# A change to a kernel

A Trainium2 kernel in Tile. Each change is traced through the code before it is run; then its result is given, and at the end why.

## The inputs

From the reference program:

~~~python
D_MODEL = 1024
BATCH = 1
SEQ = 512
DEPTH = 1
DEC_BATCH = 8
DEC_SEQ = 8
PAST_LEN = 1024
PAGE_SIZE = 128
CHUNK = 128
A_WIDTH = D_MODEL
A_GROUPS = 8
A_GDIM = A_WIDTH // A_GROUPS
N_HEADS = 16
HEAD_DIM = 64
N_KV_HEADS = 4
Q_PER_KV = N_HEADS // N_KV_HEADS
WINDOW = 128
N_BUCKETS = 32
MAX_DISTANCE = 128
D_FF = -(-8 * D_MODEL // (3 * 256)) * 256
DEEPNORM_ALPHA = (2 * DEPTH) ** 0.25
DEEPNORM_BETA = (8 * DEPTH) ** -0.25
LN_EPS = 1e-5
NEG_INF = -1e30
O_U = 0
O_V = O_U + A_WIDTH
O_Q = O_V + A_WIDTH
O_K = O_Q + N_HEADS * HEAD_DIM
O_VV = O_K + N_KV_HEADS * HEAD_DIM
O_G = O_VV + N_KV_HEADS * HEAD_DIM
IN_WIDTH = O_G + 2 * D_MODEL
kernel_name = "hybrid_gmlp_swa_sink_decoder_step"
_drawn_inputs = setup_inputs
def setup_inputs(seed: int = 0) -> dict:
    key = jax.random.key(seed)
    ks = jax.random.split(key, 24)
    f32 = jnp.float32
    nrm = lambda k, shp, sc: jax.random.normal(k, shp, f32) * sc
    return {
        "x_prompt": nrm(ks[0], (BATCH, SEQ, D_MODEL), 1.0),
        "x_sample": nrm(ks[1], (DEC_BATCH, DEC_SEQ, D_MODEL), 1.0),
        "cache_swa_k": nrm(ks[2], (DEPTH, DEC_BATCH, WINDOW, N_KV_HEADS, HEAD_DIM), 1.0),
        "cache_swa_v": nrm(ks[3], (DEPTH, DEC_BATCH, WINDOW, N_KV_HEADS, HEAD_DIM), 1.0),
        "rel_bias": nrm(ks[4], (N_BUCKETS, N_HEADS), 0.5),
        "w_in": nrm(ks[5], (DEPTH, D_MODEL, IN_WIDTH), D_MODEL ** -0.5),
        "ln_v_g": 1.0 + nrm(ks[6], (DEPTH, A_WIDTH), 0.05),
        "ln_v_b": nrm(ks[7], (DEPTH, A_WIDTH), 0.02),
        "w_s": nrm(ks[8], (DEPTH, A_GROUPS, CHUNK, CHUNK), CHUNK ** -0.5),
        "b_s": 1.0 + nrm(ks[9], (DEPTH, A_GROUPS, CHUNK), 0.1),
        "sinks": nrm(ks[10], (DEPTH, N_HEADS), 0.5),
        "w_pa": nrm(ks[11], (DEPTH, A_WIDTH, D_MODEL), A_WIDTH ** -0.5),
        "w_pb": nrm(ks[12], (DEPTH, N_HEADS * HEAD_DIM, D_MODEL), (N_HEADS * HEAD_DIM) ** -0.5),
        "w_o": nrm(ks[13], (DEPTH, D_MODEL, D_MODEL), DEEPNORM_BETA * D_MODEL ** -0.5),
        "ln1_g": 1.0 + nrm(ks[14], (DEPTH, D_MODEL), 0.05),
        "ln1_b": nrm(ks[15], (DEPTH, D_MODEL), 0.02),
        "w_gate": nrm(ks[16], (DEPTH, D_MODEL, D_FF), D_MODEL ** -0.5),
        "w_up": nrm(ks[17], (DEPTH, D_MODEL, D_FF), D_MODEL ** -0.5),
        "w_down": nrm(ks[18], (DEPTH, D_FF, D_MODEL), DEEPNORM_BETA * D_FF ** -0.5),
        "ln2_g": 1.0 + nrm(ks[19], (DEPTH, D_MODEL), 0.05),
        "ln2_b": nrm(ks[20], (DEPTH, D_MODEL), 0.02),
    }
def setup_inputs(seed=0):
    import zlib
    import numpy as np
    out = dict(_drawn_inputs(seed))
    spreads = {}
    factors = {'ln_v_b': 2.873,
     'b_s': 3.162,
     'sinks': 27.002,
     'ln1_b': 2.772,
     'ln2_b': 2.951,
     'rel_bias': 3.268}
    for name, (base, spread) in spreads.items():
        noise = np.random.default_rng([zlib.crc32(name.encode()), seed]).standard_normal(out[name].shape)
        drawn = base * np.exp(spread * noise) if base else spread * noise
        out[name] = __import__('jax').numpy.asarray(drawn.astype(out[name].dtype))
    for name, factor in factors.items():
        out[name] = (out[name] * factor).astype(out[name].dtype)
    return out
~~~

## The kernel

This version passes the check below. Parts that the changes do not touch are left out, as marked.

~~~python
import math
from contextlib import ExitStack
import numpy as np
import concourse.bacc as bacc
import concourse.bass as bass
import concourse.tile as tile
from concourse import mybir
from concourse.bass_utils import run_bass_kernel_spmd
F32 = mybir.dt.float32
F32R = mybir.dt.float32r
I32 = mybir.dt.int32
AF = mybir.ActivationFunctionType
ALU = mybir.AluOpType
AX = mybir.AxisListType
P = 128
D = 1024
KC = D // P
NP = 512
NS = 64
NT = NP + NS
HB = NT // 2
NB = NP // P
H = 16
HD = 64
G = 4
DB = 8
DS = 8
W = 128
SK = W + DS
DFF = 2816
FC = DFF // P
# ... lines 32 to 34 left out
NBKT = 32
# ... lines 36 to 38 left out
    half = NBKT // 2
# ... lines 40 to 52 left out
    col = W + np.arange(DS * SK)
# ... lines 54 to 58 left out
HALVES = ((0, 0, HB), (1, HB, NT))
EARLY = ((0, 0, 2 * P), (1, 2 * P, NT))
class Builder:
    def __init__(self, ctx, tc, I, O):
        self.tc, self.nc, self.I, self.O = tc, tc.nc, I, O
        pool = lambda name, bufs, **k: ctx.enter_context(tc.tile_pool(name=name, bufs=bufs, **k))
        self.pk = pool("pk", 1)
        self.px = pool("px", 1)
        self.pc = pool("pc", 22)
        self.pr = pool("pr", 5)
        self.ps_ = pool("psg", 4)
        self.pt = pool("pt", 2)
        self.praw = pool("praw", 3)
        self.phi = pool("phi", 4)
        self.plo = pool("plo", 4)
# ... lines 74 to 79 stand in the diff
        return self.pr.tile([P] + shape, dt, tag="r", name=name)
    def SG(self, name):
        return self.ps_.tile([P, NT], F32, tag="sg", name=name)
    def PS(self, name):
        return self.pp.tile([P, 2, 512], F32, tag="ps", name=name)
    def bank(self, name):
        return self.pb.tile([P, 512], F32, tag="b", name=name)
    def ST(self, n, name):
        return self.pst.tile([P, n], F32, tag=name, name=name)
    def split(self, hi, lo, src):
        self.nc.scalar.copy(out=hi, in_=src)
        return self.nc.vector.tensor_tensor(out=lo, in0=src, in1=hi.bitcast(F32), op=ALU.subtract)
    def fetch(self, n, parts=1):
        while len(self.raws) <= min(n, self.I["wall"].shape[0] - 1):
            i = len(self.raws)
            raw = self.praw.tile([P, 1024], F32, tag="raw", name=f"raw{i}")
            for w in range(parts):
                s = slice(w * 1024 // parts, (w + 1) * 1024 // parts)
                self.nc.sync.dma_start(out=raw[:, s], in_=self.I["wall"][i][:, s])
            self.raws.append(raw)
    def convert(self, n, parts=1, roomy=()):
        while len(self.pieces) <= min(n, self.I["wall"].shape[0] - 1):
            i = len(self.pieces)
            self.fetch(i + 2)
            if i in roomy:
                hi, lo = (self.C([1024], F32R, f"{x}{i}") for x in ("hi", "lo"))
            else:
                hi = self.phi.tile([P, 1024], F32R, tag="hi", name=f"hi{i}")
                lo = self.plo.tile([P, 1024], F32R, tag="lo", name=f"lo{i}")
            for w in range(parts):
                s = slice(w * 1024 // parts, (w + 1) * 1024 // parts)
                self.last_split = self.split(hi[:, s], lo[:, s], self.raws[i][:, s])
            self.pieces.append((hi, lo))
    def unit(self, a, parts=1, ahead=1):
        n = self.unit_no
        self.unit_no += 1
        self.convert(n + ahead, parts)
        f = lambda t: t.rearrange("p (a b) -> p a b", a=a)
        return tuple(f(t) for t in self.pieces[n])
    def weight_group(self):
# ... lines 120 to 130 stand in the diff
            k = len(ops)
            hi = self.phi.tile([P, 1024], F32R, tag="hi", name=f"ghi{n}_{k}")
            lo = self.plo.tile([P, 1024], F32R, tag="lo", name=f"glo{n}_{k}")
            self.last_split = self.split(hi[:, :w], lo[:, :w], src[:, :w])
            for i, x in enumerate(names):
                ops[x] = tuple(q(y, i).rearrange("p (c m) -> p c m", c=4) for y in (hi, lo))
        sub = lambda e, out, x, y: e.tensor_tensor(out=out, in0=x, in1=y, op=ALU.subtract)
        def sums():
# ... lines 139 to 153 stand in the diff
            xh, xl = act(c)
            on = {} if first else {"skip_group_check": True}
            self.mm(out, wh[:, c], xh, first and c == 0, False, **on)
            self.mm(out, wh[:, c], xl, False, False, **on)
            self.mm(out, wl[:, c], xh, False, last and c == 3, **on)
    def mm(self, out, l, r, start, stop, **more):
        self.last_mm = self.nc.tensor.matmul(out, l, r, start=start, stop=stop, **more)
    def fm(self, ps, u, act, blocks=HALVES, ks=range(KC)):
        wh, wl = u
        for k in ks:
            xh, xl = act(k)
            for w, xs in ((wh, (xh, xl)), (wl, (xh,))):
                for b, t0, t1 in blocks:
                    for i, x in enumerate(xs):
                        self.mm(
                            (ps[b] if isinstance(ps, list) else ps[:, b])[:, : t1 - t0], w[:, k, :], x[:, t0:t1],
                            k == 0 and w is wh and i == 0, k == KC - 1 and w is wl,
                        )
    def tm(self, out, act, wh, wl, t, first, last):
        xh, xl, xs = act
        if t < NB:
            s = slice(t * P, (t + 1) * P)
            self.mm(out, xh[:, s], wh, first, False)
            self.mm(out, xh[:, s], wl, False, False)
            self.mm(out, xl[:, s], wh, False, last)
        else:
            self.mm(out, xs, wh, first, False)
            self.mm(out, xs, wl, False, last)
# ... lines 182 to 184 left out
    def stats(self, st, z, n, half):
        if half == 0:
            st = self.pst.tile([P, 12], F32, tag="lnst", name="lnst", bufs=6)
        self.nc.vector.bn_stats(
            out=st[:n, 6 * half : 6 * half + 6], in_=z[:n, 512 * half : 512 * half + 512])
        return st
    def layer_norm(self, st, z, n, g, b):
        nc = self.nc
        mv = self.ST(2, "lnmv")
        r = self.ST(1, "lnr")
        nc.vector.bn_aggr(out=mv[:n], in_=st[:n].rearrange("p (a b) -> p a b", a=2))
        self.rstd(mv, r, n)
        nc.vector.scalar_tensor_tensor(
            out=z[:n], in0=z[:n], scalar=mv[:n, 0:1], in1=g[:n], op0=ALU.subtract, op1=ALU.mult)
        nc.vector.scalar_tensor_tensor(
            out=z[:n], in0=z[:n], scalar=r[:n], in1=b[:n], op0=ALU.mult, op1=ALU.add)
    def bcast(self, dst, src):
        self.nc.sync.dma_start(out=dst, in_=src.to_broadcast([P, src.shape[-1]]))
    def build(self):
        psum = lambda name, bufs: self.tc.tile_pool(
            name=name, bufs=bufs, space=bass.MemoryType.PSUM, reuse_waits="tile")
# ... lines 206 to 217 stand in the diff
        nc = self.nc
        self.ident = self.pk.tile([P, P], F32, name="ident")
        ones = self.SG("ones")
        nc.gpsimd.memset(ones[:, :P], 1.0)
        nc.vector.memset(ones[:, P : P + 1], 1.0)
        nc.scalar.copy(out=ones[:, P + 1 : P + 2], in_=ones[:, P : P + 1])
        nc.gpsimd.affine_select(
            out=self.ident[:], in_=ones[:, :P], pattern=[[1, P]], compare_op=ALU.is_equal,
# ... lines 226 to 231 left out
        ps = self.bank("warm")
        for _ in range(10):
            self.mm(ps, z[:, :P], z[:], True, True)
    def load_x(self):
        nc, xT = self.nc, self.I["xT"]
# ... lines 237 to 239 left out
        self.fetch(0, parts=2)
# ... lines 241 to 247 left out
    def xact(self, k):
        return self.X[:, k, :NT], self.X[:, k, NT:]
# ... lines 250 to 301 left out
        nc.scalar.copy(out=self.kraw[:, c, :], in_=ps[:, 1, HB - 192 : HB])
# ... lines 303 to 322 left out
    def values(self, between):
# ... lines 324 to 328 left out
        for t in range(NB + 1):
# ... lines 330 to 344 left out
            else:
                nc.scalar.copy(out=vout[:NS, 256:512], in_=o[NS:])
                nc.vector.tensor_tensor(
                    out=self.avS[:NS], in0=o[:NS], in1=vout[:NS, 256:512], op=ALU.add)
                self.new_rows("swa_v_sample", self.avS)
    def new_rows(self, name, rows):
        o = self.O[name]
        for b in range(DB):
            self.nc.sync.dma_start(out=o[b, W - DS :], in_=rows[DS * b : DS * b + DS])
# ... lines 354 to 365 stand in the diff
        nc = self.nc
        q0 = n * P
        sc = self.PS(f"sc{g}_{n}")
        for r in range(4):
            q = self.qs[2 * g + r // 2][:, r % 2, q0 : q0 + P]
            s = slice(q0 - P if n else 0, q0 + P if n else 2 * P)
            o = sc[:, r // 2, 256 * (r % 2) : 256 * (r % 2) + 256]
            self.mm(o, q, self.kt[g][:, 0, s], True, False)
            self.mm(o, q, self.kt[g][:, 1, s], False, True)
# ... lines 375 to 387 left out
        st = self.ST(16, "att")
        nm, rs, es, rec = (st[:, 4 * i : 4 * i + 4] for i in range(4))
        nc.vector.tensor_reduce(out=nm, in_=sel, axis=AX.X, op=ALU.max, negate=True)
        sg = self.sinks[:, 4 * g : 4 * g + 4]
# ... lines 392 to 405 left out
        po = self.bank(f"pT{g}_{n}")
# ... lines 407 to 409 left out
        pt = self.R([2, 512], F32R, f"pt{g}_{n}")
# ... lines 411 to 423 left out
        po = self.bank(f"po{g}_{n}")
# ... lines 425 to 429 left out
        nc.scalar.copy(out=bot[:HD, :512], in_=po[HD:])
# ... lines 431 to 451 left out
    def sample_scores(self, kc):
        nc = self.nc
        S = self.C([DB, SK], F32, "samS")
# ... lines 455 to 466 left out
        st = self.ST(32, "satt")
# ... lines 468 to 474 left out
        nc.scalar.activation(out=es, in_=nm, func=AF.Exp, bias=self.sink_p[:, 0:1])
        nc.vector.tensor_tensor(out=rs, in0=rs, in1=es, op=ALU.add)
        nc.vector.reciprocal(out=rec, in_=rs)
        nc.vector.tensor_tensor(
            out=S[:], in0=S[:], in1=rec.unsqueeze(2).to_broadcast([P, DB, SK]), op=ALU.mult)
        return S
    def sample_turn(self, S):
        nc = self.nc
        f32c = lambda s, n: self.C(s, F32, n)
# ... lines 484 to 505 stand in the diff
            for b in range(DB):
                self.mm(o[:, b], vc[b // 4][:, b % 4, HD * g : HD * g + HD], pT[:, b, 32 * g : 32 * g + 32],
                        False, b == DB - 1)
        for g, o in enumerate(outs):
            for r in range(4):
                i = r % 2
                dst = self.yB[g][HD * i : HD * i + HD, r // 2, NP:].rearrange("p (b t) -> p b t", b=DB)
                src = o.rearrange("p b (r t) -> p b r t", r=4)[:, :, r]
# ... lines 514 to 517 left out
    def projections_and_attention(self):
        nc = self.nc
        self.X = self.px.tile([P, KC, 2 * NT], F32R, tag="x", name="X")
        self.XS = self.C([KC, P], F32R, "XS")
        misc = self.misc = self.C([1152], F32, "misc")
        self.kraw = misc[:, :384].rearrange("p (c t) -> p c t", c=2)
        self.Z = self.C([G, 4, 32], F32, "Z")
        self.kt, self.qs, self.u, self.T = [], {}, [], []
# ... lines 526 to 529 left out
        tiles = [self.PS(f"ps0_{c}") for c in range(2)]
# ... lines 531 to 553 left out
        self.yB = []
# ... lines 555 to 560 left out
        for i, (g, n) in enumerate(blocks):
# ... lines 562 to 573 left out
            waiting = g, n, turned
# ... lines 575 to 582 left out
        S, vc = self.sample
        turned = self.sample_turn(S)
        self.sample_rest = lambda: self.sample_values(vc, *turned)
    def run(self, gen):
        for _ in gen:
            pass
    def column_tile(self, kind, c):
        ps = self.PS(f"ps{kind}{c}")
        u = self.unit(KC)
        self.fm(ps, u, self.xact, ks=range(7))
        yield
        self.fm(ps, u, self.xact, ks=range(7, KC))
# ... lines 595 to 604 left out
    def small_tables(self):
        nc, misc = self.nc, self.misc
        self.cmask = misc[:, 384:512].bitcast(I32)
        one = self.SG("one")
# ... lines 609 to 617 left out
        self.bcast(self.sinks, self.I["sinks"])
        nc.sync.dma_start(out=self.sink_p[:, 0:1], in_=self.I["sinks_p"])
        nc.gpsimd.tensor_scalar_mul(self.nsinks, self.sinks, -1.0)
        nc.gpsimd.tensor_scalar_mul(self.sink_p[:, 1:2], self.sink_p[:, 0:1], -1.0)
        m = one[:, 256:264]
        nc.gpsimd.affine_select(
            out=m, in_=one[:, :DB], pattern=[[-DS, DB]], compare_op=ALU.is_ge, fill=0.0, base=0,
            channel_multiplier=1)
# ... lines 626 to 637 stand in the diff
        lnb = self.C([D], F32, "lnvb")
        self.bcast(lng[:], self.I["ln_v_g"])
        self.bcast(lnb[:], self.I["ln_v_b"])
        ws = self.C([8, P], F32, "ws")
        nc.sync.dma_start(out=ws[:], in_=self.I["wsT"])
        nc.gpsimd.affine_select(
            out=ws[:], in_=ws[:], pattern=[[0, 8], [1, P]], compare_op=ALU.is_ge, fill=0.0, base=0,
# ... lines 645 to 651 stand in the diff
                out=wd[DS * b : DS * b + DS, :, DS * b : DS * b + DS], in_=self.I["wsT"][:DS, :, :DS])
        nc.gpsimd.affine_select(
            out=wd[:NS], in_=wd[:NS], pattern=[[0, 8], [1, NS]], compare_op=ALU.is_ge, fill=0.0, base=0,
# ... lines 655 to 753 stand in the diff
        nc.scalar.copy(out=t[:, :NT], in_=src[:])
        nc.vector.tensor_tensor(
            out=t[:, NT + NS :], in0=src[:, :NP], in1=t[:, :NP].bitcast(F32), op=ALU.subtract)
        nc.vector.tensor_tensor(
            out=t[:, NT : NT + NS], in0=src[:, NP:], in1=t[:, NP:NT].bitcast(F32), op=ALU.subtract)
        return t
    def tmact(self, t):
        return t[:, :NP], t[:, NT + NS :], t[:, NP : NP + 2 * NS]
    def residual(self, t, z, acc, s):
        nc = self.nc
        if t < NB:
            return nc.vector.scalar_tensor_tensor(
                out=z[:, s], in0=z[:, s], scalar=ALPHA, in1=acc, op0=ALU.mult, op1=ALU.add)
        else:
            low = self.SG("low")
            nc.scalar.copy(out=low[:NS, :512], in_=acc[NS:])
            nc.vector.scalar_tensor_tensor(
                out=z[:NS, s], in0=z[:NS, s], scalar=ALPHA, in1=low[:NS, :512], op0=ALU.mult, op1=ALU.add)
            return nc.vector.tensor_tensor(out=z[:NS, s], in0=z[:NS, s], in1=acc[:NS], op=ALU.add)
    def output_projection(self):
        nc = self.nc
        lng = self.C([D], F32, "ln1g")
        lnb = self.C([D], F32, "ln1b")
# ... lines 777 to 782 left out
        self.x1T = self.px.tile([P, KC, 2 * NT], F32R, tag="x", name="x1T")
        self.x1raw = [[self.C([4 * HB], F32, f"x1raw{a}{c}") for c in range(2)] for a in range(2)]
        acc = self.accumulators("o0")
        for n in range(4):
            wh, wl = self.unit(2, ahead=int(n < 3))
            for t in range(NB + 1):
                for i in range(2):
                    k = 2 * n + i
                    self.tm(acc[t], self.tmact(self.m[k]), wh[:, i], wl[:, i], t, k == 0, k == KC - 1)
        st = [None] * (NB + 1)
        rows = [P] * NB + [NS]
        for t in range(NB + 1):
            self.residual(t, z[t], acc[t], slice(0, 512))
            st[t] = self.stats(None, z[t], rows[t], 0)
        n = self.unit_no
        self.convert(n + 6, roomy=range(n, n + 4))
        us = [self.unit(2) for _ in range(4)]
# ... lines 800 to 807 stand in the diff
            for c in range(2):
                src = pt[c][:, : 4 * n].rearrange("p (k t) -> p k t", k=4)
                for a in range(2):
                    t0, t1 = max(t * P, a * HB), min(t * P + n, a * HB + HB)
                    if t0 < t1:
                        nc.scalar.copy(
                            out=self.x1raw[a][c].rearrange("p (k t) -> p k t", k=4)[:, :, t0 - a * HB : t1 - a * HB],
                            in_=src[:, :, t0 - t * P : t1 - t * P])
                hi = self.x1T[:, 4 * c : 4 * c + 4, t * P : t * P + n]
                lo = self.x1T[:, 4 * c : 4 * c + 4, NT + t * P : NT + t * P + n]
# ... lines 818 to 828 stand in the diff
                    self.layer_norm(st[n], z[n], rows[n], lng, lnb)
            if i in (2, 3):
                turn(order[i - 2])
        self.turn = turn
        self.x1 = z
    def ffn(self):
        nc = self.nc
# ... lines 836 to 842 stand in the diff
        turns = [(2, (spare[0], spare[3])), (NB, (spare[1][:, :256], spare[1][:, 256:])),
                 (3, (spare[0], spare[2]))]
        for i in range(4):
            self.fm(ps[i], us[i], act, blocks=EARLY[:1])
            if i < 3:
                self.turn(*turns[i])
        for i in range(4):
            self.fm(ps[i], us[i], act, blocks=EARLY[1:])
            if i % 2:
                sg = self.SG(f"silu{i // 2}")
                for b, t0, t1 in EARLY:
# ... lines 854 to 875 stand in the diff
        tt = lambda e, out, x, y, op: e.tensor_tensor(out=out, in0=x, in1=y, op=op)
        tt(nc.vector, a22, a21, a22, ALU.add)
        tt(nc.gpsimd, a21, a11, a21, ALU.subtract)
        tt(nc.vector, a11, a22, a11, ALU.subtract)
        tt(nc.vector, a12, a12, a11, ALU.subtract)
        out = []
        for i, src in ((0, a22), (1, a11), (3, a12), (2, a21)):
            hi, lo = (self.C([4, HB], F32R, f"S{i}{x}") for x in "hl")
            f = lambda t: t.rearrange("p c t -> p (c t)")
# ... lines 885 to 939 stand in the diff
        self.bcast(lng[:, 0], self.I["ln2_g"])
        self.bcast(lng[:, 1], self.I["ln2_b"])
        nu = FC // 2
        banks = lambda name, n: [self.bank(f"{name}_{i}") for i in range(n)]
# ... lines 944 to 956 stand in the diff
            self.residual(t, self.x1[t], acc[t], slice(0, 512))
            st[t] = self.stats(None, self.x1[t], rows[t], 0)
        *acc, spare = banks("d1", NB + 2)
        t3 = [acc[NB - 1][:, :256], spare[:, :256]]
        last = 4
        for n in range(nu - last):
            wh, wl = self.unit(2)
# ... lines 964 to 973 left out
        us = [self.unit(2) for _ in range(last)]
        def rest(t, out, c):
            for k in range(2 * (nu - last), FC):
                wh, wl = us[k // 2 - (nu - last)]
                self.tm(out, self.tmact(self.h[k]), wh[:, k % 2, c], wl[:, k % 2, c], t,
                        False, k == FC - 1)
# ... lines 980 to 1018 left out
def _weights(w_in, w_pa, w_pb, w_o, w_gate, w_up, w_down):
    units = []
    def fm(w):
        units.append(w.reshape(KC, P, P).transpose(1, 0, 2).reshape(P, 1024))
    def pair(w1, w2):
        b = [w.reshape(2, KC // 2, P, P).transpose(0, 2, 1, 3).reshape(2, P, 512) for w in (w1, w2)]
        units.append(np.concatenate([b[0][0], b[1][0]], 1))
        units.append(np.concatenate([b[1][1], b[0][1]], 1))
    def tm(w):
        n = w.shape[1]
        a = 1024 // n
        w = w.reshape(-1, a, P, n).transpose(0, 2, 1, 3)
        units.extend(w.reshape(-1, P, 1024))
    o_v, o_q, o_k, o_av, o_g = 1024, 2048, 3072, 3328, 3584
    col = lambda o, c: w_in[:, o + P * c : o + P * c + P]
    tm(np.concatenate([col(o_k, 0), col(o_q, 0)], 1))
    fm(col(o_q, 1))
    tm(w_in[:, o_av:o_g])
    fm(col(o_q, 2))
    start = {"q": o_q, "k": o_k, "u": 0, "g": o_g}
    for kind, c in FILLS:
# ... lines 1040 to 1052 stand in the diff
        g, u = (w[:, P * j : P * j + P] for w in (w_gate, w_up))
        if j < 2:
            fm(g)
            fm(u)
        else:
            pair(g, u)
    for i in range(2):
        tm(w_down[:, 512 * i : 512 * i + 512])
# ... lines 1061 to 1095 left out
    I = {
        n: nc.dram_tensor(f"in_{n}_dram", v.shape, mybir.dt.from_np(v.dtype), kind="ExternalInput").ap()
        for n, v in arrays.items()
    }
    O = {
        n: nc.dram_tensor(f"out_{n}_dram", s, F32, kind="ExternalOutput").ap()
        for n, (s, _) in _OUTS.items()
    }
# ... lines 1104 to 1111 left out
~~~

## The check

Each version is built for the chip and then run in the instruction-level simulator with its race detector on. The run must end, and the outputs must be finite and agree with the reference within bounds. A version can fail by a data race, a semaphore race, a deadlock, NaN or inf, wrong values, a read of memory that it has not written, or a refusal by the build. The simulator fills memory that was never written with NaN and refuses most reads of bytes that still belong to an earlier tile. Tile gives a tile its slot at its first write; tiles of one tag take their slots in the order in which the code first writes them, while other ready work may be reordered; a deadlock over slots is found when the kernel is built.

## Change 1, to the kernel above

~~~diff
--- before.py
+++ after.py
@@ -74,6 +74,7 @@
         self.pst = pool("pst", 4)
         self.pd = pool("pd", 1, space=bass.MemoryType.DRAM)
         self.unit_no, self.raws, self.pieces = 0, [], []
+        self.rest, self.todo, self.spots = None, [], ()
     def C(self, shape, dt, name):
         return self.pc.tile([P] + shape, dt, tag="c", name=name)
     def R(self, shape, dt, name):
@@ -120,11 +121,11 @@
         nc = self.nc
         n = self.unit_no
         self.unit_no += 2
-        self.fetch(n + 2)
+        self.fetch(n + 1)
         q = lambda t, i: t[:, 512 * i : 512 * i + 512]
         a, b = self.raws[n], self.raws[n + 1]
         self.pieces += [None, None]
-        t = self.pt.tile([P, 1536], F32, tag="t", name=f"t{n}")
+        t = self.pt.tile([P, 1024], F32, tag="t", name=f"t{n}")
         ops = {}
         def parts(src, *names):
             w = 512 * len(names)
@@ -139,15 +140,74 @@
             sub(nc.vector, q(t, 0), q(b, 0), q(a, 1))
             sub(nc.vector, q(a, 1), q(a, 1), q(a, 0))
             sub(nc.gpsimd, q(t, 1), q(b, 0), q(a, 1))
-            sub(nc.gpsimd, q(t, 2), q(b, 1), q(t, 1))
-        return {
-            "ops": ops,
-            "sums": sums,
-            "1": lambda: (parts(a, "B11", "T1"), self.fetch(n + 3)),
-            "2": lambda: parts(t, "T3", "T2"),
-            "3": lambda: (parts(b, "B22", "B21"), self.fetch(n + 4)),
-            "4": lambda: parts(t[:, 1024:], "T4"),
+        def step1():
+            parts(a, "B11", "T1")
+            self.fetch(n + 2)
+        def step3():
+            parts(b, "B22", "B21")
+            sub(nc.gpsimd, q(b, 1), q(b, 1), q(t, 1))
+        def step4():
+            parts(b[:, 512:], "T4")
+            self.fetch(n + 5)
+        return {"ops": ops, "sums": sums, "1": step1, "2": lambda: parts(t, "T3", "T2"), "3": step3, "4": step4}
+    def units_ahead(self):
+        one = lambda: self.convert(len(self.pieces))
+        return {"sums": lambda: None, "1": one, "2": one, "3": one}
+    def first_pair(self):
+        self.w = self.weight_group()
+        for x in ("sums", "1", "2", "3"):
+            self.w[x]()
+    def spare(self, spot):
+        if spot in self.spots and self.todo:
+            self.todo.pop(0)()
+    def pair(self, name, left, g, u, first, final, more):
+        nc = self.nc
+        x, y, z = (self.bank(f"{n}{name}")[:, :HB] for n in "xyz")
+        lo, hi = slice(0, HB), slice(HB, NT)
+        w, rest = self.w, self.rest
+        nxt = self.weight_group() if more else self.units_ahead()
+        go = lambda out, n, first=True: self.product(out, w["ops"][n], left[n], first, True)
+        add = lambda t, s, ps: nc.vector.tensor_tensor(out=t[:, s], in0=ps, in1=t[:, s], op=ALU.add)
+        nxt["sums"]()
+        go(x, "B11")
+        nc.scalar.copy(out=g[:, lo], in_=x)
+        self.spare(0)
+        go(z, "T1")
+        nc.scalar.copy(out=u[:, hi], in_=z)
+        nxt["1"]()
+        if rest:
+            rest()
+        w["4"]()
+        self.spare(2)
+        go(x, "T2", False)
+        nc.scalar.copy(out=u[:, lo], in_=x)
+        self.spare(3)
+        go(z, "B22", False)
+        add(u, lo, z)
+        go(y, "B21")
+        add(g, lo, y)
+        first()
+        nxt["3"]()
+        go(x, "T3", False)
+        add(u, hi, x)
+        nxt["2"]()
+        def finish():
+            go(x, "T4", False)
+            final(x)
+        self.rest, self.w = finish, nxt
+    def end_pairs(self):
+        self.rest()
+        self.rest = None
+    @staticmethod
+    def left(x, S):
+        out = {
+            "B11": lambda c: (x[:, c, :HB], x[:, c, NT : NT + HB]),
+            "B21": lambda c: (x[:, 4 + c, :HB], x[:, 4 + c, NT : NT + HB]),
+            "T4": lambda c: (x[:, 4 + c, HB:NT], x[:, 4 + c, NT + HB :]),
         }
+        for n, (hi, lo) in zip(("T1", "T2", "T3", "B22"), S):
+            out[n] = lambda c, hi=hi, lo=lo: (hi[:, c], lo[:, c])
+        return out
     def product(self, out, w, act, first, last):
         wh, wl = w
         for c in range(4):
@@ -206,12 +266,11 @@
         with psum("pp0", 3) as self.pp, psum("pb0", 2) as self.pb:
             self.constants()
             self.projections_and_attention()
-        with psum("pp", 4) as self.pp:
+        with psum("pb", 8) as self.pb:
             self.sample_first()
             self.gmlp()
             self.merge()
             self.output_projection()
-        with psum("pb", 8) as self.pb:
             self.ffn()
             self.ffn_down()
     def constants(self):
@@ -354,12 +413,12 @@
     def key_outputs(self):
         nc = self.nc
         kout = self.SG("kout")
-        ps = self.PS("pskout")
+        ps = self.bank("pskout")
         for c in range(2):
-            nc.tensor.transpose(ps[:, 0, P * c : P * c + P], self.kraw[:, c, :P], self.ident[:])
-            nc.tensor.transpose(ps[:NS, 0, 256 + P * c : 256 + P * c + P], self.kraw[:, c, P:], self.ident[:])
-        nc.scalar.copy(out=kout[:, :256], in_=ps[:, 0, :256])
-        nc.scalar.copy(out=kout[:NS, 256:512], in_=ps[:NS, 0, 256:512])
+            nc.tensor.transpose(ps[:, P * c : P * c + P], self.kraw[:, c, :P], self.ident[:])
+            nc.tensor.transpose(ps[:NS, 256 + P * c : 256 + P * c + P], self.kraw[:, c, P:], self.ident[:])
+        nc.scalar.copy(out=kout[:, :256], in_=ps[:, :256])
+        nc.scalar.copy(out=kout[:NS, 256:512], in_=ps[:NS, 256:512])
         nc.sync.dma_start(out=self.O["swa_k_prompt"], in_=kout[:, :256])
         self.new_rows("swa_k_sample", kout[:, 256:512])
     def attention_scores(self, g, n):
@@ -484,22 +543,23 @@
         pnew = self.SG("pnew")
         nc.vector.tensor_copy(
             out=pnew[:, :NS].rearrange("p (b j) -> p b j", b=DB), in_=S[:, :, W:])
-        ps = self.PS("pst")
-        for b in range(DB):
-            nc.tensor.transpose(ps[:, b // 4, P * (b % 4) : P * (b % 4) + P], S[:, b, :W], self.ident[:])
         pT = f32c([DB, P], "spT")
-        self.turned = nc.scalar.copy(out=pT.rearrange("p (c b) q -> p c (b q)", c=2), in_=ps[:])
-        ps2 = self.PS("pst2")
-        nc.tensor.transpose(ps2[:NS, 0, :P], pnew[:, :NS], self.ident[:])
+        for c in range(2):
+            ps = self.bank(f"pst{c}")
+            for b in range(4):
+                nc.tensor.transpose(ps[:, P * b : P * b + P], S[:, 4 * c + b, :W], self.ident[:])
+            self.turned = nc.scalar.copy(out=pT[:, 4 * c : 4 * c + 4].rearrange("p b q -> p (b q)"), in_=ps)
+        ps2 = self.bank("pst2")
+        nc.tensor.transpose(ps2[:NS, :P], pnew[:, :NS], self.ident[:])
         pN = f32c([DB, P], "spN")
         nc.vector.tensor_tensor(
-            out=pN[:NS], in0=ps2[:NS, 0, :P].unsqueeze(1).to_broadcast([NS, DB, P]),
+            out=pN[:NS], in0=ps2[:NS, :P].unsqueeze(1).to_broadcast([NS, DB, P]),
             in1=self.bmask[:NS].unsqueeze(2).to_broadcast([NS, DB, P]), op=ALU.mult)
         return pT, pN
     def sample_values(self, vc, pT, pN):
         nc = self.nc
-        po = self.PS("pso")
-        outs = [po[:HD, g // 2, 256 * (g % 2) : 256 * (g % 2) + 256].rearrange("p (b q) -> p b q", b=DB)
+        po = [self.bank(f"pso{c}") for c in range(2)]
+        outs = [po[g // 2][:HD, 256 * (g % 2) : 256 * (g % 2) + 256].rearrange("p (b q) -> p b q", b=DB)
                 for g in range(G)]
         for g, o in enumerate(outs):
             self.mm(o, self.avS[:NS, HD * g : HD * g + HD], pN[:NS, :, 32 * g : 32 * g + 32], True, False)
@@ -626,12 +686,6 @@
         nc.gpsimd.affine_select(
             out=self.bmask, in_=m, pattern=[[DS, DB]], compare_op=ALU.is_ge, fill=0.0, base=DS - 1,
             channel_multiplier=-1)
-    def gate(self, ps, j):
-        if j % 2 == 0:
-            self.T.append(self.C([2, NT], F32, f"T{j}"))
-        return self.nc.scalar.activation(
-            out=self.T[j // 2][:, j % 2].rearrange("p (b c) -> p b c", b=2), in_=ps[:, :, :HB],
-            func=AF.Sigmoid)
     def gmlp(self):
         nc = self.nc
         lng = self.C([D], F32, "lnvg")
@@ -645,7 +699,7 @@
             channel_multiplier=-1)
         bs = self.C([8, P], F32, "bs")
         self.bcast(bs.rearrange("p g t -> p (g t)"), self.I["b_s"])
-        wd = self.C([8, NS], F32, "wd")
+        wd = self.pk.tile([P, 8, NS], F32, name="wd")
         nc.gpsimd.memset(wd[:NS], 0.0)
         for b in range(DB):
             nc.sync.dma_start(
@@ -655,99 +709,149 @@
             channel_multiplier=-1)
         v = [self.R([D], F32, f"v{t}") for t in range(NB + 1)]
         st = [None] * (NB + 1)
-        for half in range(2):
+        rows = [P] * NB + [NS]
+        def tile(t, out, u, ks):
+            for k in ks:
+                wh, wl = u[k // 2]
+                self.tm(out, (*self.xact(k), self.XS[:, k, :]), wh[:, k % 2], wl[:, k % 2], t, k == 0, k == KC - 1)
+        def evacuate(t, acc, half):
             s = slice(512 * half, 512 * half + 512)
-            acc = self.accumulators(f"v{half}")
-            for n in range(4):
-                wh, wl = self.unit(2)
-                for t in range(NB + 1):
-                    for i in range(2):
-                        k = 2 * n + i
-                        self.tm(acc[t], (*self.xact(k), self.XS[:, k, :]), wh[:, i], wl[:, i], t, k == 0, k == KC - 1)
-                if n == 0 and half == 0:
-                    self.sample_rest()
-            for t in range(NB):
-                nc.scalar.activation(out=v[t][:, s], in_=acc[t], func=AF.Gelu_apprx_tanh)
-                st[t] = self.stats(st[t], v[t], P, half)
-            low = self.SG(f"vlow{half}")
-            nc.scalar.copy(out=low[:NS, :512], in_=acc[NB][NS:])
-            nc.vector.tensor_tensor(out=low[:NS, :512], in0=acc[NB][:NS], in1=low[:NS, :512], op=ALU.add)
-            nc.scalar.activation(out=v[NB][:NS, s], in_=low[:NS, :512], func=AF.Gelu_apprx_tanh)
-            st[NB] = self.stats(st[NB], v[NB], NS, half)
+            if t < NB:
+                nc.scalar.activation(out=v[t][:, s], in_=acc, func=AF.Gelu_apprx_tanh)
+            else:
+                low = self.SG(f"vlow{half}")
+                nc.scalar.copy(out=low[:NS, :512], in_=acc[NS:])
+                nc.vector.tensor_tensor(out=low[:NS, :512], in0=acc[:NS], in1=low[:NS, :512], op=ALU.add)
+                nc.scalar.activation(out=v[t][:NS, s], in_=low[:NS, :512], func=AF.Gelu_apprx_tanh)
+            st[t] = self.stats(st[t], v[t], rows[t], half)
+        norm = lambda t: self.layer_norm(st[t], v[t], rows[t], lng, lnb)
+        acc = self.accumulators("v0")
+        for n in range(4):
+            u = {n: self.unit(2)}
+            for t in range(NB + 1):
+                tile(t, acc[t], u, (2 * n, 2 * n + 1))
+            if n == 0:
+                self.sample_rest()
+            if n == 1:
+                self.input_sums()
+        for t in range(NB + 1):
+            evacuate(t, acc[t], 0)
         with self.tc.issue_after(self.turned.ins):
             for t in self.u:
                 nc.scalar.activation(out=t[:], in_=t[:], func=AF.Gelu_apprx_tanh)
-        for t in range(NB + 1):
-            n = P if t < NB else NS
-            self.layer_norm(st[t], v[t], n, lng, lnb)
-        nc.sync.dma_start(out=self.O["gmlp_v_sample"], in_=v[NB][:NS])
+        us = [self.unit(2, ahead=int(n < 3)) for n in range(4)]
+        for t in range(3):
+            acc = self.bank(f"acc_v1_{t}")
+            tile(t, acc, us, range(KC))
+            evacuate(t, acc, 1)
+            norm(t)
+        acc = [self.bank(f"acc_v1_{t}") for t in (3, NB)]
+        for k in range(KC):
+            for t in (3, NB):
+                tile(t, acc[t - 3], us, (k,))
+        for t in (3, NB):
+            evacuate(t, acc[t - 3], 1)
         self.v, self.ws, self.wd, self.bs = v, ws, wd, bs
+        def norm_last():
+            norm(NB)
+            nc.sync.dma_start(out=self.O["gmlp_v_sample"], in_=v[NB][:NS])
+        self.todo = [lambda: norm(3), norm_last]
+    def input_sums(self):
+        nc = self.nc
+        S = [[self.C([4, HB], F32R, f"X{n}{i}") for i in "hl"] for n in ("S1", "S2", "S4")]
+        tt = lambda e, out, x, y, op: e.tensor_tensor(out=out, in0=x, in1=y, op=op)
+        for c in range(4):
+            p, q = self.SG(f"xr{c}"), self.SG(f"xr{c + 4}")
+            nc.sync.dma_start(out=p[:], in_=self.I["xT"][:, c])
+            nc.sync.dma_start(out=q[:], in_=self.I["xT"][:, c + 4])
+            a11, a21, a12, a22 = p[:, :HB], p[:, HB:], q[:, :HB], q[:, HB:]
+            tt(nc.gpsimd, a22, a21, a22, ALU.add)
+            tt(nc.vector, a11, a22, a11, ALU.subtract)
+            tt(nc.vector, a12, a12, a11, ALU.subtract)
+            for (hi, lo), a in zip(S, (a22, a11, a12)):
+                self.split(hi[:, c], lo[:, c], a)
+        self.XSums = S
+    def input_sum3(self):
+        nc = self.nc
+        hi, lo = self.X[:, :4, HB:NT], self.X[:, :4, NT + HB :]
+        for c in range(4):
+            p = self.SG(f"xs{c}")
+            nc.sync.dma_start(out=p[:], in_=self.I["xT"][:, c])
+            nc.gpsimd.tensor_tensor(out=p[:, HB:], in0=p[:, :HB], in1=p[:, HB:], op=ALU.subtract)
+            self.split(hi[:, c], lo[:, c], p[:, HB:])
+        return hi, lo
     def accumulators(self, name):
-        t = [self.PS(f"acc_{name}_{i}") for i in range(3)]
-        return [t[i // 2][:, i % 2, :] for i in range(NB + 1)]
+        return [self.bank(f"acc_{name}_{i}") for i in range(NB + 1)]
     def spatial_gate(self, g):
         nc = self.nc
         cs = slice(P * g, P * g + P)
-        ps = self.PS(f"sgu{g}")
+        ps, pn = (self.bank(f"sgu{g}_{i}") for i in range(2))
         for c in range(NB):
-            self.mm(ps[:, 0, P * c : P * c + P], self.v[c][:, cs], self.ws[:, g], True, True)
-        self.mm(ps[:, 1, :NS], self.v[NB][:NS, cs], self.wd[:NS, g], True, True)
-        y = self.SG(f"ya{g}")
-        f = lambda a: a.rearrange("p (c t) -> p c t", c=NB)
-        nc.vector.tensor_tensor(
-            out=f(y[:, :NP]), in0=f(ps[:, 0]), in1=self.bs[:, g].unsqueeze(1).to_broadcast([P, NB, P]),
-            op=ALU.add)
-        f = lambda a: a.rearrange("p (b t) -> p b t", b=DB)
-        nc.vector.tensor_tensor(
-            out=f(y[:, NP:]), in0=f(ps[:, 1, :NS]),
-            in1=self.bs[:, g, :DS].unsqueeze(1).to_broadcast([P, DB, DS]), op=ALU.add)
-        nc.vector.tensor_tensor(out=y[:], in0=y[:], in1=self.u[g // 2][:, g % 2], op=ALU.mult)
-        t = self.C([2, NT], F32R, f"yA{g}")
-        self.split(t[:, 0], t[:, 1], y[:])
-        return t
+            self.mm(ps[:, P * c : P * c + P], self.v[c][:, cs], self.ws[:, g], True, True)
+        self.mm(pn[:, :NS], self.v[NB][:NS, cs], self.wd[:NS, g], True, True)
+        u = self.u[g // 2][:, g % 2]
+        bs = self.bs[:, g]
+        for out, tok, bias, n in ((ps, slice(0, NP), bs, NB), (pn[:, :NS], slice(NP, NT), bs[:, :DS], DB)):
+            f = lambda a: a.rearrange("p (c t) -> p c t", c=n)
+            nc.vector.tensor_tensor(
+                out=f(out), in0=f(out), in1=bias.unsqueeze(1).to_broadcast([P, n, bias.shape[1]]), op=ALU.add)
+            nc.vector.tensor_tensor(out=u[:, tok], in0=out, in1=u[:, tok], op=ALU.mult)
     def merge(self):
         nc = self.nc
-        half = lambda a: a.rearrange("p (b c) -> p b c", b=2)
-        def gate(j, name, sg):
-            ps = self.PS(f"ps{name}{j}")
-            self.fm(ps, self.unit(KC), self.xact)
-            return nc.scalar.activation(out=half(sg), in_=ps[:, :, :HB], func=AF.Sigmoid)
+        for t in self.T:
+            nc.scalar.activation(out=t[:], in_=t[:], func=AF.Sigmoid)
+        left = self.left(self.X, (*self.XSums[:2], self.input_sum3(), self.XSums[2]))
+        self.first_pair()
+        T = [self.T[0][:, i] for i in range(2)]
+        gB = []
+        yA, yB = [], []
+        def part(dst, src, pool, name):
+            t = pool([2, NT], F32R, name)
+            self.split(t[:, 0], t[:, 1], src)
+            dst.append(t)
+        def gates(i, g, u, more):
+            def final(x):
+                self.copied = nc.scalar.activation(out=g[:, HB:], in_=x, func=AF.Sigmoid)
+                nc.scalar.activation(out=u[:], in_=u[:], func=AF.Sigmoid)
+            first = lambda: nc.scalar.activation(out=g[:, :HB], in_=g[:, :HB], func=AF.Sigmoid)
+            self.pair(f"g{i}", left, g, u, first, final, more)
+        self.todo += [self.key_outputs] + [lambda g=g: self.spatial_gate(g) for g in range(8)]
+        self.todo += [lambda g=g: part(yA, self.u[g // 2][:, g % 2], self.R, f"yA{g}") for g in range(4)]
+        self.spots = (2, 3)
+        with self.tc.manual_schedule():
+            for i in range(7):
+                if i in (3, 4):
+                    g, u = (self.SG(f"gb{i}_{k}") for k in range(2))
+                else:
+                    t = self.C([2, NT], F32, f"T{i}")
+                    g, u = t[:, 0], t[:, 1]
+                (T if i < 3 else gB).extend((g, u))
+                gates(i, g, u, i < 6)
+        for w in self.todo:
+            w()
+        self.todo, self.spots = [], ()
+        self.end_pairs()
+        for g in range(len(yA), 8):
+            part(yA, self.u[g // 2][:, g % 2], self.C, f"yA{g}")
         def product(j, name, y):
-            ps = self.PS(f"ps{name}{j}")
+            ps = [self.bank(f"ps{name}{j}_{b}") for b in range(2)]
             self.fm(ps, self.unit(KC), lambda k: (y[k][:, 0], y[k][:, 1]))
             return ps
-        yA = []
-        for t in self.T:
-            nc.scalar.activation(out=t[:], in_=t[:], func=AF.Sigmoid)
-        for j in range(2, 8):
-            ps = self.PS(f"psga{j}")
-            self.fm(ps, self.unit(KC), self.xact)
-            copied = self.gate(ps, j)
-            if j == 2:
-                self.key_outputs()
-            for g in range(len(yA), min(8, max(0, 3 * j - 10))):
-                yA.append(self.spatial_gate(g))
-        T = [t[:, i] for t in self.T for i in range(2)]
+        def times(ps, x, out):
+            for b, t0, t1 in HALVES:
+                nc.vector.tensor_tensor(out=out[:, t0:t1], in0=ps[b][:, :HB], in1=x[:, t0:t1], op=ALU.mult)
         for j in range(8):
-            ps = product(j, "pa", yA)
-            with self.tc.issue_after(self.last_split.ins):
-                nc.vector.tensor_tensor(out=half(T[j]), in0=ps[:, :, :HB], in1=half(T[j]), op=ALU.mult)
-        with self.tc.issue_after(copied.ins):
+            times(product(j, "pa", yA), T[j], T[j])
+        with self.tc.issue_after(self.copied.ins):
             for n, src in (("swa_k_sample", "cache_k"), ("swa_v_sample", "cache_v")):
                 nc.scalar.dma_start(out=self.O[n][:, : W - DS], in_=self.I[src][:, DS:])
-        yB = []
         for j in range(8):
-            t = self.C([2, NT], F32R, f"yBs{j}")
-            self.split(t[:, 0], t[:, 1], self.yB[j // 2][:, j % 2])
-            yB.append(t)
+            part(yB, self.yB[j // 2][:, j % 2], self.C, f"yBs{j}")
         self.m = []
         for j in range(8):
-            sg = self.SG(f"gb{j}")
-            gate(j, "gb", sg[:])
-            ps = product(j, "pb", yB)
-            nc.vector.tensor_tensor(out=half(sg[:]), in0=ps[:, :, :HB], in1=half(sg[:]), op=ALU.mult)
-            nc.gpsimd.tensor_tensor(out=sg[:], in0=sg[:], in1=T[j], op=ALU.add)
-            self.m.append(self.stacked(sg, f"m{j}"))
+            times(product(j, "pb", yB), gB[j], gB[j])
+            nc.gpsimd.tensor_tensor(out=gB[j][:], in0=gB[j][:], in1=T[j], op=ALU.add)
+            self.m.append(self.stacked(gB[j], f"m{j}"))
     def stacked(self, src, name):
         nc = self.nc
         t = self.C([2 * NT], F32R, name)
@@ -800,8 +904,7 @@
         def turn(t, pt=None):
             n = rows[t]
             if pt is None:
-                pt = self.PS(f"x1t{t}")
-                pt = pt[:, 0], pt[:, 1]
+                pt = [self.bank(f"x1t{t}_{c}") for c in range(2)]
             for k in range(KC):
                 nc.tensor.transpose(
                     pt[k // 4][:, n * (k % 4) : n * (k % 4) + n], z[t][:n, P * k : P * k + P], self.ident[:n, :n])
@@ -818,11 +921,11 @@
                 self.split(hi, lo, src)
         order = (0, 1, 2, NB, 3)
         for i, t in enumerate(order):
-            ps = self.PS(f"acc_o1_{t}")
+            ps = self.bank(f"acc_o1_{t}")
             for k in range(KC):
                 wh, wl = us[k // 2]
-                self.tm(ps[:, 0], self.tmact(self.m[k]), wh[:, k % 2], wl[:, k % 2], t, k == 0, k == KC - 1)
-            summed = self.residual(t, z[t], ps[:, 0], slice(512, 1024))
+                self.tm(ps, self.tmact(self.m[k]), wh[:, k % 2], wl[:, k % 2], t, k == 0, k == KC - 1)
+            summed = self.residual(t, z[t], ps, slice(512, 1024))
             self.stats(st[t], z[t], rows[t], 1)
             for n in order[max(0, i - 1) : i] + (order[4:] if i == 4 else ()):
                 with self.tc.issue_after(summed.ins):
@@ -836,7 +939,8 @@
         x1T = self.x1T
         act = lambda k: (x1T[:, k, :NT], x1T[:, k, NT:])
         self.h = []
-        self.hraw = [self.C([2, NT], F32, "hraw0")]
+        h0 = self.C([2, NT], F32, "hraw0")
+        self.hraw = [h0[:, i] for i in range(2)]
         us = [self.unit(KC, ahead=0) for _ in range(4)]
         ps = [[self.bank(f"ffn0_{i}_{b}") for b in range(2)] for i in range(4)]
         spare = [p[1] for p in ps]
@@ -854,22 +958,15 @@
                     s = slice(t0, t1)
                     nc.scalar.activation(out=sg[:, s], in_=ps[i - 1][b][:, : t1 - t0], func=AF.Silu)
                     nc.vector.tensor_tensor(
-                        out=self.hraw[0][:, i // 2, s], in0=ps[i][b][:, : t1 - t0], in1=sg[:, s], op=ALU.mult)
-        S = self.combinations()
-        left = {
-            "B11": lambda c: (x1T[:, c, :HB], x1T[:, c, NT : NT + HB]),
-            "B21": lambda c: (x1T[:, 4 + c, :HB], x1T[:, 4 + c, NT : NT + HB]),
-            "T4": lambda c: (x1T[:, 4 + c, HB:NT], x1T[:, 4 + c, NT + HB :]),
-        }
-        for x, (hi, lo) in zip(("T1", "T2", "T3", "B22"), S):
-            left[x] = lambda c, hi=hi, lo=lo: (hi[:, c], lo[:, c])
-        w = self.weight_group()
-        for x in ("sums", "1", "2", "3"):
-            w[x]()
-        self.rest = None
+                        out=self.hraw[i // 2][:, s], in0=ps[i][b][:, : t1 - t0], in1=sg[:, s], op=ALU.mult)
+        left = self.left(x1T, self.combinations())
+        self.first_pair()
+        self.spots = (3,)
         with self.tc.manual_schedule():
             for j in range(2, FC):
-                w = self.ffn_group(j, w, left, j + 1 == FC)
+                if j >= FC - 3:
+                    self.todo.append(lambda n=j - FC + 4: self.stack_h(n))
+                self.ffn_pair(j, left)
     def combinations(self):
         nc = self.nc
         (a11, a12), (a21, a22) = self.x1raw
@@ -885,55 +982,25 @@
             self.split(f(hi), f(lo), src)
             out.append((i, (hi, lo)))
         return [x for _, x in sorted(out, key=lambda o: o[0])]
-    def ffn_group(self, j, w, left, last):
-        nc = self.nc
-        x, y, z = (self.bank(f"{n}{j}")[:, :HB] for n in "xyz")
+    def ffn_pair(self, j, left):
+        nc = self.nc
         g, u = self.SG(f"g{j}"), self.SG(f"u{j}")
-        lo, hi = slice(0, HB), slice(HB, NT)
-        nxt = None if last else self.weight_group()
-        prepare = (lambda k: None) if last else (lambda k: nxt[k]())
-        ops = w["ops"]
-        go = lambda out, n, first=True: self.product(out, ops[n], left[n], first, True)
-        add = lambda t, s, ps: nc.vector.tensor_tensor(out=t[:, s], in0=ps, in1=t[:, s], op=ALU.add)
+        if j >= FC - 2:
+            h = u[:]
+        else:
+            if j % 2 == 0:
+                self.hpair = self.C([2, NT], F32, f"hraw{j}")
+            h = self.hpair[:, j % 2]
+        self.hraw.append(h)
         silu = lambda s, src: nc.scalar.activation(out=g[:, s], in_=src, func=AF.Silu)
-        rest = self.rest
-        prepare("sums")
-        go(x, "B11")
-        nc.scalar.copy(out=g[:, lo], in_=x)
-        go(z, "T1")
-        nc.scalar.copy(out=u[:, hi], in_=z)
-        prepare("1")
-        if rest:
-            rest()
-        w["4"]()
-        go(x, "T2", False)
-        nc.scalar.copy(out=u[:, lo], in_=x)
-        go(z, "B22", False)
-        add(u, lo, z)
-        go(y, "B21")
-        add(g, lo, y)
-        silu(lo, g[:, lo])
-        prepare("3")
-        go(x, "T3", False)
-        add(u, hi, x)
-        prepare("2")
-        if j % 2 == 0:
-            if j + 2 < FC:
-                self.hraw.append(self.C([2, NT], F32, f"hraw{j}"))
-            else:
-                t = self.pt.tile([P, 1536], F32, tag="t", name=f"hraw{j}")
-                self.hraw.append(t[:, : 2 * NT].rearrange("p (a b) -> p a b", a=2))
-        h = self.hraw[-1][:, j % 2]
-        def finish():
-            go(x, "T4", False)
-            silu(hi, x)
+        def final(x):
+            silu(slice(HB, NT), x)
             nc.vector.tensor_tensor(out=h, in0=u[:], in1=g[:], op=ALU.mult)
-        self.rest = finish
-        return nxt
+        self.pair(f"f{j}", left, g, u, lambda: silu(slice(0, HB), g[:, :HB]), final, j + 1 < FC)
     def stack_h(self, n):
         while len(self.h) < min(n, FC):
             j = len(self.h)
-            self.h.append(self.stacked(self.hraw[j // 2][:, j % 2], f"h{j}"))
+            self.h.append(self.stacked(self.hraw[j], f"h{j}"))
     def ffn_down(self):
         nc = self.nc
         lng = self.px.tile([P, 2, D], F32, tag="x", name="ln2")
@@ -944,13 +1011,13 @@
         acc = banks("d0", NB + 1)
         for n in range(nu):
             wh, wl = self.unit(2)
-            self.stack_h(2 * n + 6)
+            self.stack_h(2 * n + 4)
             for t in range(NB + 1):
                 for i in range(2):
                     k = 2 * n + i
                     self.tm(acc[t], self.tmact(self.h[k]), wh[:, i], wl[:, i], t, k == 0, k == FC - 1)
             if n == 0:
-                self.rest()
+                self.end_pairs()
         st = [None] * (NB + 1)
         rows = [P] * NB + [NS]
         for t in range(NB + 1):
@@ -1040,13 +1107,11 @@
         fm(col(start[kind], c))
     for i in range(2):
         tm(w_in[:, o_v + 512 * i : o_v + 512 * i + 512])
-    for j in range(2, 8):
-        fm(col(o_g, j))
-    for j in range(8):
-        fm(w_pa[:, P * j : P * j + P])
-    for j in range(8):
-        fm(col(o_g + D, j))
-        fm(w_pb[:, P * j : P * j + P])
+    for j in range(2, 16, 2):
+        pair(col(o_g, j), col(o_g, j + 1))
+    for w in (w_pa, w_pb):
+        for j in range(8):
+            fm(w[:, P * j : P * j + P])
     for i in range(2):
         tm(w_o[:, 512 * i : 512 * i + 512])
     for j in range(FC):
~~~

### Trace

1. Hunks in order.
- `__init__`: adds `rest`, `todo`, `spots`.
- `weight_group`: `fetch(n + 1)`; tag "t" shrinks to 1024 columns; T4 is written in place into `q(b, 1)`; `step4` fetches to `n + 5` (tag "raw", 3 slots). New `pair`, `spare`, `left`.
- `build`: one PSUM pool `pb` of 8 banks from `sample_first` to the end.
- `key_outputs`, `sample_turn`, `sample_values`: `PS` tiles become `bank` tiles.
- `gate` removed.
- `gmlp`: `wd` moves to `pk`; `input_sums` takes six "c" tiles and "sg" tiles; norms 3 and NB go to `todo`.
- `spatial_gate`: VectorE writes PSUM, result in place in `u`.
- `merge`: seven Strassen pairs under `manual_schedule`; `gb` tiles in "sg" (4 slots), `yA0..3` in "r" (5 slots), the rest in "c" (22 slots).
- `turn`, `acc_o1`: banks.
- `ffn`: `hraw` per column, `stack_h` through `todo`.
- `ffn_down`: `stack_h(2 * n + 4)`, `end_pairs`.
- `_weights`: gate columns 2..15 paired.

2. Algebra and layout. `pair` stores a = [B11, B12], b = [B22, B21]. `sums` gives t0 = B22−B12 (T3), a1 = B12−B11 (T1), t1 = B22−T1 (T2). `step3` gives B21−T2, the old `q(t, 2)`, after `parts(b, ...)` has read B21; Tile tracks that write-after-read. Bank x accumulates P1, +S2·T2, +S3·T3, +A22·T4. The last term uses the raw A22 from `left["T4"]`: with S1 = A21+A22 the variant yields A21·B11+A22·B21. Check of the B21 coefficient: A22 from T4 alone, correct. `input_sums` forms S1, S2 = S1−A11, S4 = A12−S2; `input_sum3` forms A11−A21. The zip order (S1, S2, S3, S4) onto T1, T2, T3, B22 matches `combinations`.

3. Does `input_sum3` destroy live X? It overwrites `X[:, :4, HB:NT]` and the low part, which is A21. `left` reads only `x[:, c, :HB]`, `x[:, 4+c, :HB]`, `x[:, 4+c, HB:NT]` and their low parts. All `gmlp` matmuls on `xact` come earlier in the code, and `merge` no longer calls `xact`. That overwrite is safe.

4. Unit order. Seven pairs take 14 units, then 8 `pa`, 8 `pb`, as `_weights` now lays out. T = 2 + 6 = 8 entries; gB = 4 pairs × 2 = 8. `us` ends with `ahead=0`, so `pieces` has no converted unit where `weight_group` appends `None`. Indices hold.

5. Raw slots, with n the first pair unit. `first_pair`: raws n, n+1; step1 frees n and fetches n+2. Pair 0: `weight_group` fetches n+3; live are n+1, n+2, n+3. `nxt["1"]` frees n+2, fetches n+4. `w["4"]` frees n+1, fetches n+5. Pair 1: sums read n+4, n+5, with n+3 live; step1 frees n+4, fetches n+6; step4 frees n+3, fetches n+7. Three slots suffice. After the last pair step4 fetches to n+5 with `units_ahead` converting n+2, n+3, n+4 in turn; each DMA waits only for a split that is reachable.

6. hi/lo slots (4). Live entering a pair: "1", "3", "2" of w, plus T4 of the previous. `nxt["1"]` follows `go T1`, which frees w1. `w["4"]` follows `rest()`, which frees the old T4. `nxt["3"]` follows B21, `nxt["2"]` follows T3. The rotation closes each time.

7. `todo` in `merge`: norm(3), norm_last, key_outputs, 8 gates, 4 parts = 15. Spots 2 and 3 over 7 pairs pop 14: pair 0 the norms, pair 1 key_outputs and sg0, pairs 2–4 sg1..sg6, pair 5 sg7 and yA0, pair 6 yA1, yA2; yA3 runs after. Norms precede every spatial gate. `kout` (pair 1) is released by DMAs before `gb3`, `gb4` hold all four "sg" slots. Do later "sg" tiles need a slot before those free? `gb` tiles are gB[0..3], freed by `stacked` in the pb loop; the next `SG` is `low` in `output_projection`. No cycle. "r": v0..v4 are released after sg7, so yA0 in pair 5 finds a slot.

8. PSUM in pairs. x, y, z per pair plus the previous x until `finish`, which runs before spot 2; spatial gates add two banks per spot. Peak is about 3 + 4 = 7 of 8. The fp32 VectorE write to PSUM with one PSUM input is legal. `skip_group_check` continuation on x is alone in its bank. In `gmlp`: 5 accumulators, 2 `pso` banks, 7.

9. "c" slots during the pairs, 22 available. Certain from the printed lines: XSums 6; `u` 4 (`u[g // 2]`, g<8); `yB` 4 (read in the pb part); `self.T[0]` 1; `ws`, `bs` 2; `lng`, `lnb` 2; `misc` 1 (kraw until key_outputs). That is 20 at pair 0; XS is released after the last v1 matmul, vc, pT, pN after `sample_values`. T0 makes 21; norms free 2, giving 19. T1 20, key_outputs frees misc if its other readers are done: 19. T2 20; T5 21, sg7 frees ws, bs: 19; T6 20. Fits. The allocation of `u` and `yB` is in omitted lines.

10. "c" at `input_sums`, a tight point. Live: XS, misc, u 4, yB 4, T 1, lng, lnb, ws, bs = 15, plus six = 21, with vc 2, pT, pN released by `sample_rest` at n == 0, before `input_sums` at n == 1. Up to 15 + 4 = 19 before, 21 after. Fits with one spare, unless an omitted tile stays live.

11. "c" after the pairs. After the pairs XSums is free: live u 2, yB 4, T tiles 4, gB tiles 2 = 12. After pa yA frees: 10; yBs 8 with yB freeing: 14; m 8 arrive: at most 22, with T and gB tiles freeing at odd j and yBs at the end. At j = 7: yBs freed by the product, so the peak is at j = 6: yBs 8 + m 7 + T 1 + gB 1 = 17.

12. `ffn`. `todo` gets `stack_h(1)`, `(2)`, `(3)` at j = 19, 20, 21, reading hraw 0..2, long written. "c" at j = 19: S 8, hraw 10, x1 tiles (allocation omitted; if five in "c" the sum is 23 even before the change, so they sit elsewhere), h0 makes 19. j = 20: h1 20, hraw0 frees 19; h2 20. In `ffn_down`, n = 0 needs h0..h3: at most 21, with S still counted; the last reads of S are in pair 21, before `end_pairs`. "sg": u20 persists as h20; g19 and u19 free at finish(19) in pair 20. Pair 20 writes g20 and u20 before `rest()`: g19, u19, g20, u20 = 4. Pair 21: g20, u20, g21, u21 = 4. Later `low` finds freed slots. Banks: x21 plus 5 accumulators.

13. SBUF. `pt` loses 2 × 2048 B; `wd` adds 8·64·4 = 2048 B. `yA0..3` in "r" make its 5 slots 512 B larger each, 2560 B, so the net is 512 B larger.

14. Weighing. No step leads to a certain fault. The residual risks are a slot deadlock in "c" at `input_sums` (21 of 22, with omitted tiles) and a builder check on the new `manual_schedule`. The riskiest access is the in-place overwrite of X in `input_sum3`, closed by `left` reading only `x[:, c, :HB]` and its low part for chunks 0..3. The forecast is a pass.

Verdict before the run: it passes the check (chance of passing: 66 in 100).

### Result

The version passed the check. It also gave the right result on a Trainium2 chip.

## Why change 1 passed

A near version deadlocked:

~~~text
DeadlockException: Deadlock detected!
Tile ya5_3537 (needed by I-3538, InstTensorTensor from kernel.py::791) is waiting for a slot of tag 'sg' of pool 'psg' (bufs=4); all of that tag's slots are held by gb3_0_3324, gb3_1_3325, gb4_0_3469, gb4_1_3470.
Tile raw44_3652 (needed by I-3653, InstDMACopy from kernel.py::99) is waiting for a slot of tag 'raw' of pool 'praw' (bufs=3); all of that tag's slots are held by raw41_3383, raw42_3508, raw43_3528.
Tile zg5_3617 (needed by I-3635, InstMatmult from kernel.py::220) is waiting for a slot of tag 'b' of pool 'pb' (bufs=8); all of that tag's slots are held by sgu5_0_3530, sgu5_1_3531, sgu6_0_3554, sgu6_1_3555, xg4_3471, xg5_3615, yg4_3472, zg4_3473.
[cut]
~~~

From that version to this one (the hunks that bear on the fault; 5 others are left out):

~~~diff
--- before.py
+++ after.py
@@ -787,15 +790,11 @@
             self.mm(ps[:, P * c : P * c + P], self.v[c][:, cs], self.ws[:, g], True, True)
         self.mm(pn[:, :NS], self.v[NB][:NS, cs], self.wd[:NS, g], True, True)
-        y = self.SG(f"ya{g}")
-        f = lambda a: a.rearrange("p (c t) -> p c t", c=NB)
-        nc.vector.tensor_tensor(
-            out=f(y[:, :NP]), in0=f(ps), in1=self.bs[:, g].unsqueeze(1).to_broadcast([P, NB, P]),
-            op=ALU.add)
-        f = lambda a: a.rearrange("p (b t) -> p b t", b=DB)
-        nc.vector.tensor_tensor(
-            out=f(y[:, NP:]), in0=f(pn[:, :NS]),
-            in1=self.bs[:, g, :DS].unsqueeze(1).to_broadcast([P, DB, DS]), op=ALU.add)
         u = self.u[g // 2][:, g % 2]
-        nc.vector.tensor_tensor(out=u, in0=y[:], in1=u, op=ALU.mult)
+        bs = self.bs[:, g]
+        for out, tok, bias, n in ((ps, slice(0, NP), bs, NB), (pn[:, :NS], slice(NP, NT), bs[:, :DS], DB)):
+            f = lambda a: a.rearrange("p (c t) -> p c t", c=n)
+            nc.vector.tensor_tensor(
+                out=f(out), in0=f(out), in1=bias.unsqueeze(1).to_broadcast([P, n, bias.shape[1]]), op=ALU.add)
+            nc.vector.tensor_tensor(out=u[:, tok], in0=out, in1=u[:, tok], op=ALU.mult)
     def merge(self):
         nc = self.nc
~~~

The tightest place is tag "sg": `pool("psg", 4)`. In `merge`, pairs 3 and 4 take `self.SG(f"gb{i}_{k}")`, four tiles whose last reads are in the pb loop, after every pair. The rule comes from the code and the message: a tile of a full tag waits for a release, so from pair 4 until the pb loop no other "sg" tile can be written.

With `spots = (2, 3)`, `todo` pops two items per pair: gates 5 and 6 fall in pair 4, gate 7 in pair 5. The near version's `spatial_gate` began its evacuation with `y = self.SG(f"ya{g}")`. The message shows `ya5` waiting on "sg", held by `gb3_0`, `gb3_1`, `gb4_0`, `gb4_1`. Their release needs the pb loop, which follows the pa loop, which needs `yA5` and so gate 5. The other waits likely follow: `sgu5` and `sgu6` keep four of 8 banks unread, `zg5` gets none, and `raw44` stalls behind it. Tile found this while building, so no program resulted.

The passing version adds the bias in place in PSUM, `out=f(out), in0=f(out)`, and multiplies into `u[:, tok]`; it takes no "sg" tile. The kernel before the change also had `ya{g}`, but there `gb{j}` was taken one per trip after all gates.

The trace in hindsight. Step 7 decided it: no `SG` tile is requested between `gb3`, `gb4` and the pb loop; step 8 passed the in-place PSUM write that makes this so. Step 14 ranked "c" and the X overwrite above "sg", the place that broke in the near version.

Step 11's peak holds. "At most 22" is a loose bound, 14 + 8. The peak of 17 is right and is also reached at j = 4 (8 + 5 + 2 + 2) and at j = 5, where the GpSimd add, the last read of `T[5]`, precedes the first write of `m5`: 8 + 6 + 1 + 2.

Steps 9, 10, 12 rested on left-out allocations; the pass settles those and the `manual_schedule` doubt.

To carry over. When a change makes tiles of a small tag live across a long stretch (four `gb` tiles in 4 "sg" slots), list every tile of that tag first written inside the stretch, including those in deferred `todo` calls, and check that none is needed before the holders are released.
